# A change to a kernel

A Trainium2 kernel in raw Bass. Each change is traced through the code before it is run; then its result is given, and at the end why.

## The inputs

From the reference program:

~~~python
D_MODEL = 2048
BATCH = 1
SEQ = 256
DEPTH = 2
PLE_DIM = 256
EPS = 1e-6
RW_HEAD_DIM = 64
RW_WIDTH = D_MODEL // 4
RW_HEADS = RW_WIDTH // RW_HEAD_DIM
RW_DECAY_RANK = 32
RW_AAA_RANK = 32
RW_GATE_RANK = 96
RW_LN_EPS = 64e-5
RW_COLS = 3 * RW_WIDTH + RW_DECAY_RANK + RW_AAA_RANK + RW_GATE_RANK
GD_HEAD_DIM = 128
GD_WIDTH = 3 * D_MODEL // 8
GD_HEADS = GD_WIDTH // GD_HEAD_DIM
GD_CONV = 5
GD_CHUNK = 64
GD_COLS = 4 * GD_WIDTH + 4 * GD_HEADS
ML_V_DIM = 128
ML_QK_DIM = 64
ML_WIDTH = D_MODEL - RW_WIDTH - GD_WIDTH
ML_HEADS = ML_WIDTH // ML_V_DIM
ML_CHUNK = 64
ML_GATE_CAP = 15.0
ML_COLS = 2 * ML_HEADS * ML_QK_DIM + 2 * ML_WIDTH + 4 * ML_HEADS
N_IN = RW_COLS + GD_COLS + ML_COLS
D_FF = 11 * D_MODEL // 4
FFN_CONV = 3
kernel_name = "hybrid_rwkv7_gdn_mlstm_encoder"
~~~

The reference program's inputs, by name, type and shape:

~~~text
x: float32 [1, 256, 2048]
p: float32 [2, 1, 256, 256]
norm_mix: float32 [2, 2048]
w_in: float32 [2, 2048, 7120]
rw_shift_mu: float32 [2, 2, 1696]
rw_w0: float32 [2, 2, 512]
rw_w2: float32 [2, 2, 32, 512]
rw_a0: float32 [2, 2, 512]
rw_a2: float32 [2, 2, 32, 512]
rw_g2: float32 [2, 96, 512]
rw_k_k: float32 [2, 512]
rw_k_a: float32 [2, 512]
rw_r_k: float32 [2, 8, 64]
rw_ln_g: float32 [2, 512]
rw_ln_b: float32 [2, 512]
gd_conv_w: float32 [2, 5, 2304]
gd_a_log: float32 [2, 2, 6]
gd_dt_bias: float32 [2, 2, 6]
gd_norm_g: float32 [2, 128]
ml_i_bias: float32 [2, 2, 6]
ml_f_bias: float32 [2, 2, 6]
ml_norm_g: float32 [2, 768]
w_out: float32 [2, 2048, 2048]
norm_ffn: float32 [2, 2048]
w_up: float32 [2, 2048, 11264]
ffn_conv_w: float32 [2, 3, 11264]
ffn_conv_b: float32 [2, 11264]
w_down: float32 [2, 5632, 2048]
norm_ple: float32 [2, 2048]
w_ple_gate: float32 [2, 2048, 2048]
w_ple_proj: float32 [2, 256, 2048]
norm_final: float32 [2048]
~~~

## The kernel

This version passes the check below. Parts that the changes do not touch are left out, as marked.

~~~python
from contextlib import ExitStack
import math
import concourse.bass as bass
from concourse import mybir
from concourse.bass import ds
F32 = mybir.dt.float32
F32R = mybir.dt.float32r
BF16 = mybir.dt.bfloat16
I16 = mybir.dt.int16
ALU = mybir.AluOpType
ACT = mybir.ActivationFunctionType
AX_X = mybir.AxisListType.X
# ... lines 13 to 17 left out
def trunk(nc, x, p, norm_mix, w_in, rw_shift_mu, rw_w0, rw_w2, rw_a0, rw_a2, rw_g2, rw_k_k, rw_k_a,
# ... lines 19 to 32 left out
    GP, MP = GH // 2, MH // 2
    TAPS, FTAPS = gd_conv_w.shape[1], ffn_conv_w.shape[1]
    FF = w_down.shape[1]
    FT = FF // P
# ... lines 37 to 60 left out
    NO = D // 512
# ... lines 62 to 70 left out
    OUT_SLOTS = 2 * NO
# ... lines 72 to 85 left out
    with ExitStack() as ctx:
        def mono(ap, k=None):
            return ap.rearrange("p a c -> p (a c)")
# ... lines 89 to 106 left out
        UA = at("UA", [P, KT - 4, T], u_place + 8192)
# ... lines 108 to 116 left out
        ones = sb("ones", [P, P])
# ... lines 118 to 124 left out
        epsb = sb("epsb", [P, 4])
# ... lines 126 to 130 left out
        pin = mono(heads[:, PT:PT + NT * PLE // P, :]).rearrange("p (t c) -> p t c", t=NT)
# ... lines 132 to 158 left out
        KB = [at(f"KB{d}", [P, 2, T], u_place + 2048 * d) for d in range(2)]
# ... lines 160 to 188 left out
        ewg = [UA[:, 2 + 2 * j:4 + 2 * j, :] for j in range(2)]
# ... lines 190 to 193 left out
        msq = mono(KB[1][:, :, :]).rearrange("p (k c) -> p k c", c=P)
# ... lines 195 to 204 left out
        ps = [ctx.enter_context(nc.psum_tensor(f"ps{i}", [P, 512], F32)) for i in range(8)]
        NAMES = """consts masks h_in rows_in mixp_in pin_in proj_in nf_in mixp_free w2_in mln_in
# ... lines 207 to 211 left out
            gd_sp gd_ln gd_gl gd_cum gd_cumc gd_exp gd_silu gd_sq gd_ssq gd_rn gd_vt gd_vtc gd_qk gd_kt gd_ktc gd_sc
            gd_gb gd_arg gd_d gd_dm gd_rhs gd_u gd_uf gd_state gd_s0 gd_ks gd_rs gd_us gd_usc gd_y
            gd_ss gd_rstd gd_done
            ml_x ml_tanh ml_f ml_ln ml_g ml_rt ml_rows ml_back ml_backc ml_expm ml_sig ml_in ml_sc ml_mb ml_arg ml_d
            ml_dm ml_p ml_num ml_numc ml_ss ml_rstd ml_done
            yt_psum yt_hi yt_ready wo_evac wo_added up_glow up_gsum up_gact up_gconv up_silu up_vlow up_vsum up_vact up_vconv up_done p_turned pt_ready ple_psum ple_sig
            fin_out0 fin_out1 out_done""".split()
        S = {n: sem(n) for n in NAMES}
# ... lines 220 to 260 left out
        def mixer_params(L):
# ... lines 262 to 264 left out
            for i, src in enumerate((gd_dt_bias, gd_a_log, ml_i_bias, ml_f_bias)):
# ... lines 266 to 288 left out
        def _(sp):
# ... lines 290 to 307 left out
            with sp.Fori(0, DEPTH) as L:
                base = sp.snap(L * SL)
                gated = sp.snap(L * NU + (NU + 1))
                for i, b in enumerate(blocks):
# ... lines 312 to 321 left out
                for g in range(GP + 1):
                    for i in range(NO):
                        for j, k in enumerate(OUT_ROWS[g]):
# ... lines 325 to 362 left out
        def _(pool):
# ... lines 364 to 366 left out
            for dst, v in ((ones[:], 1.0), (one_h[:], 1.0), (ident[:], 0.0), (headones[:], 0.0), (prow, 0.0),
                           (epsb[:, 0:1], EPS), (epsb[:, 1:2], RW_LN_EPS), (epsb[:, 2:3], 1.0)):
# ... lines 369 to 381 left out
            sel(incl[0][:], ones[:], ALU.is_ge, 0, [[1, P]], -1)
            sel(incl[1][:], ones[:], ALU.is_ge, 0, [[-1, P]], 1)
# ... lines 384 to 406 left out
            with pool.Fori(0, DEPTH) as L:
                base = pool.snap(L * SL)
                def rw_products(c):
# ... lines 410 to 415 left out
                    for d in range(2):
                        pool.tensor_tensor(KB[d][:, 0, :], ch[:, 5 - 5 * d, :], k_, ALU.mult)
                        pool.tensor_tensor(KB[d][:, 1, :], ch[:, 4, :], swa[c][:, 1, d, :], ALU.mult)
                    pool.drain()
                    pool.tensor_tensor(ch[:, 3, :], KB[0][:, 0, :], KB[1][:, 0, :], ALU.add)
                    pool.drain()
                    pool.tensor_tensor(ch[:, 3, :], ch[:, 3, :], ch[:, 2, :], ALU.mult).then_inc(S["rw_cf"], 1)
                    for d in range(2):
                        pool.wait_ge(S["rw_exp"], n2 + (d + 1))
                        pool.tensor_tensor(KB[d][:, :, :], KB[d][:, :, :], bmid(ew[d][:, 1, :], 2), ALU.mult)
# ... lines 426 to 439 left out
                o2 = mono(OL[:, 0:2, :], 2)
# ... lines 441 to 481 left out
                def add_partial(count, i):
                    pool.wait_ge(S["wo_evac"], count + (i + 1))
                    hh = H[:, :, 512 * (i % NO):512 * (i % NO) + 512]
                    pool.tensor_tensor(hh, hh, partial[i % 2][:, :, :], ALU.add).then_inc(S["wo_added"], 1)
                for i in range(GP):
                    n = pool.snap(L * (2 * GP) + i * 2)
                    sg = pool.snap(base + i * OUT_SLOTS)
                    ng = pool.snap(L * (GP * NO) + i * NO)
                    if i:
                        pool.wait_ge(S["gd_ss"], L * GP + i)
                        split_lo(sg, SL_OUT)
                        pool.wait_ge(S["gd_arg"], pool.snap(n * 2) + 1)
                        split_lo(sg, SL_OUT + 1)
# ... lines 495 to 502 left out
                    if i:
                        add_partial(ng, -2)
                        split_lo(sg, SL_OUT + 2)
                    split_lo(sg, SL_OUT + 3)
                    if i:
                        add_partial(ng, -1)
                    split_lo(sg, SL_OUT + 4)
                    add_partial(ng, 0)
                    split_lo(sg, SL_OUT + 5)
# ... lines 512 to 519 left out
                    split_lo(sg, SL_OUT + 6)
                    split_lo(sg, SL_OUT + 7)
                    add_partial(ng, 1)
                pool.wait_ge(S["yt_ready"], L * 8 + (2 * GP + 2))
                add_partial(ng, 2)
                add_partial(ng, 3)
# ... lines 526 to 534 left out
        def _(pe):
# ... lines 536 to 541 left out
            def mm(o_, a, b, start, stop):
                return pe.matmul(o_, a, b, start=start, stop=stop, skip_group_check=True)
# ... lines 544 to 554 left out
            def turn_params(banks):
                for j in range(PT):
                    last = turn(ps[banks[j // 4]][:, (j % 4) * P:(j % 4 + 1) * P], prow[:, j, :])
# ... lines 558 to 575 left out
            def keep_busy(bank=3):
                mm(ps[bank][:, 0:T], one_h[:, :], lev[0][:, 0:4, :], True, True)
            def keep_quarters_busy(bank=3):
                for half in HALVES:
                    mm(ps[bank][half, 0:T], one_h[half, half], lev[0][half, 0:4, :], True, True)
            def rw_norms(c, n, banks=(1, 5)):
                pe.wait_ge(S["rw_sq"], n + 1)
                mm(ps[banks[0]][:, 0:T], headones[:], ch[:, 2, :], True, True).then_inc(S["rw_ssq"], 1)
                for j, matrix in enumerate((ident, centre)):
                    for t in range(NT):
                        last = mm(ps[banks[1]][:, j * T + t * P:j * T + (t + 1) * P], zrw[:, c + 2 * RC, t * P:(t + 1) * P], matrix[:],
# ... lines 587 to 593 left out
            def rw_strict(c, n2):
                for d in range(2):
                    pe.wait_ge(S["rw_ops"], n2 + (d + 1))
                    for h in range(2):
                        for t in range(NT):
                            hp = slice(64 * h, 64 * h + 64)
                            last = mm(ps[4 * d + h][:, t * P:(t + 1) * P], KB[d][hp, 1, t * P:(t + 1) * P],
                                      ARC[c % 2][d][hp, t, 0, :], True, True)
                    last.then_inc(S["rw_nt"], 1)
            def rw_scores(c, d):
                for h in range(2):
                    for t in range(NT):
                        hp = slice(64 * h, 64 * h + 64)
                        last = mm(ps[4 * d + 2 - h][:, t * T:(t + 1) * T], KB[d][hp, 0, t * P:(t + 1) * P],
# ... lines 608 to 660 left out
            def turn_chunk(q, g, bank):
                pe.wait_ge(S["h_chunk"], q)
                for t in range(NT):
                    for c in range(4):
                        last = turn(ps[bank + t][:, c * P:(c + 1) * P], H[:, t, (4 * g + c) * P:(4 * g + c + 1) * P])
# ... lines 666 to 670 left out
            for L in range(DEPTH):
                base = pe.snap(L * SL)
                hq = L * (3 * NO)
                def turn_scales(q, bank):
                    pe.wait_ge(S["rstd_ready"], q)
                    for t in range(NT):
                        last = mm(ps[bank][:, t * P:(t + 1) * P], small[:, 4 + t:5 + t].to_broadcast([P, P]), ident[:], True, True)
                    last.then_inc(S["rep_psum"], 1)
                nb = pe.snap(L * NB)
                def lora(c, banks):
                    for j in range(2):
                        for d in range(2):
                            last = mm(ps[banks[j]][:, d * T:(d + 1) * T], w2sb[RD * j:RD * (j + 1), d, c * P:(c + 1) * P],
# ... lines 684 to 708 left out
                for i, (kind, b, c0, tiles) in enumerate(blocks):
# ... lines 710 to 742 left out
                def gate_sums():
# ... lines 744 to 748 left out
                    for t in range(NT):
                        last = mm(ps[5][:, 64 + 2 * GH * t:64 + 2 * GH * (t + 1)], ones[:], gates[:, 0, t, :], True, True)
                    last.then_inc(S["gd_cum"], 1)
                def rw_pair(c, more):
# ... lines 753 to 758 left out
                    def output_scores():
                        if c:
                            pe.wait_ge(S["rw_yc"], n)
                        for d in range(2):
                            pe.wait_ge(S["rw_scc"], n8 + (d + 3))
                            for h in range(2):
                                for t in range(NT):
                                    hp = slice(64 * h, 64 * h + 64)
                                    last = mm(ps[4 * d + 1 + 2 * h][:, T * (1 - h) + t * P:T * (1 - h) + (t + 1) * P], KB[d][hp, 1, t * P:(t + 1) * P],
                                              ar[d][hp, t, 1, :], True, True)
                            last.then_inc(S["rw_sc"], 1)
                    def keys_turned():
                        for d in range(2):
                            pe.wait_ge(S["rw_scc"], n8 + (d + 5))
                            F = FIRST[d]
                            for j in range(2):
                                last = turn(ps[4 * d + 3][:, T + j * P:T + (j + 1) * P], KB[d][:, j, F * P:(F + 1) * P])
# ... lines 776 to 873 left out
                def ml_pair(n, n2, stage):
                    if stage == 1:
                        pe.wait_ge(S["ml_in"], n + 1)
                        for d in range(2):
                            for h in range(2):
                                last = mm(ps[4 * d + 3][:, h * T:(h + 1) * T], small[mh, 8 + h:9 + h].to_broadcast([MH, P]),
                                          mrow[d], True, True)
                            last.then_inc(S["ml_mb"], 1)
                    if stage == 2:
                        pe.wait_ge(S["ml_arg"], n2 + 2)
                        for h in range(2):
                            hp = slice(64 * h, 64 * h + 64)
                            for j in range(NT):
                                last = mm(ps[4 * h + 3][:, j * T:(j + 1) * T], KB[0][hp, 1, j * P:(j + 1) * P],
                                          KB[0][hp, 0, :], True, True)
                        last.then_inc(S["ml_sc"], 1)
                    if stage in (4, 5):
                        d = stage - 4
                        if d == 0:
                            pe.wait_ge(S["ml_p"], n2 + 2)
                        else:
                            pe.wait_ge(S["ml_numc"], n2 + 1)
                        for h in range(2):
                            for t in range(NT):
                                js = [j for j in range(NT) if (j <= t if d == 0 else j >= t)]
                                for j in js:
                                    last = mm(ps[4 * h + 3][:, t * (P + 1):(t + 1) * (P + 1)],
                                              ml_flat(d)[:, h, j, t * P:(t + 1) * P], V1[:, j, h, 0:P + 1], j == js[0],
                                              j == js[-1])
                        last.then_inc(S["ml_num"], 1)
                def ml_back():
                    pe.wait_ge(S["ml_rows"], L + 1)
                    for j, rowt in enumerate((TN[0], TT[0])):
                        rr = mono(rowt[0:MH, :, :], 4)
# ... lines 908 to 912 left out
                def turn_out(g):
# ... lines 914 to 916 left out
                    else:
                        pe.wait_ge(S["gd_done"], L * GP + g)
                        pe.wait_ge(S["wo_evac"], L * (GP * NO) + (NO * g - 1))
                        cols = [c0 + T * (g - 1) + P * c for c0 in (RW, RW + GW) for c in range(2)]
                    for t in range(NT):
                        for c, col in enumerate(cols):
                            last = turn(ps[(1, 5)[t]][:, c * P:(c + 1) * P], YB[:, t, col:col + P])
                        last.then_inc(S["yt_psum"], 1)
                def out_slot(g, s, banks=OUT_BANKS):
                    i, j = divmod(s, 2)
                    if s == 0:
                        pe.wait_ge(S["yt_ready"], L * 8 + (2 * g + 2))
                    if g < GP and s in (2, 4):
                        pe.wait_ge(S["wo_evac"], L * (GP * NO) + (NO * g + s // 2))
                    slot = SL_OUT + OUT_SLOTS * g + s
                    slot_wait(base, slot)
                    for t in range(NT):
                        for kk in range(KS):
                            c = KS * j + kk
# ... lines 936 to 951 stand in the diff
                                o_ = slice((2 * h + t) * P, (2 * h + t + 1) * P)
                                row = (8 if j else 0) + 2 * t + d
                                last = mm((ps[2 + d] if j else ps[4 * d])[:, o_], gs[:, row, h:h + 1].to_broadcast([P, P]), ident[:],
                                          True, True)
                        last.then_inc(S["gd_gb"], 1)
                    decays(0, 0)
                    if i:
# ... lines 959 to 964 stand in the diff
                    pe.wait_ge(S["gd_rn"], n + 1)
                    if i == 0:
                        turn_out(i)
                    pe.wait_ge(S["gd_qk"], n + 1)
                    for h in range(2):
# ... lines 970 to 975 stand in the diff
                    last.then_inc(S["gd_vt"], 1)
                    if i:
                        turn_out(i)
                    pe.wait_ge(S["gd_arg"], pe.snap(n2 * 2) + 4)
                    for h in range(2):
                        for t in range(NT):
                            last = turn(ps[3][:, (2 * h + t) * P:(2 * h + t + 1) * P], AR[h][:, t, 0, :])
                    last.then_inc(S["gd_kt"], 1)
                    out_slot(i, 0)
                    def before_t():
                        pe.wait_ge(S["gd_vtc"], n + 1)
                        pe.wait_ge(S["gd_ktc"], n + 1)
                    invert(m2, lambda d, j: scores[d][:, 2, j, :], {lv: lambda lv=lv: ml_pair(n, n2, lv) for lv in (1, 2, 4, 5)},
                           {(0, "x", 1): lambda: out_slot(i, 1), (0, "t", 0): before_t, (2, "t", 0): lambda: out_slot(i, 2),
# ... lines 990 to 1011 left out
                        for j in range(2):
                            for h in range(2):
                                last = mm(ps[4 * d + 2][:, (2 * j + h) * P:(2 * j + h + 1) * P], AR[h][:, B, j, :],
                                          S0g[d][:, h, :], True, True)
                        last.then_inc(S["gd_ks"], 1)
                    for d in range(2):
                        B = 1 - FIRST[d]
                        pe.wait_ge(S["gd_rs"], n2 + (d + 1))
                        for h in range(2):
                            last = mm(ps[4 * d][:, (2 + h) * P:(3 + h) * P], TT[d][:, 2 * h + B, :], rf[d][:, h, :], True, True)
                        last.then_inc(S["gd_us"], 1)
                    for d in range(2):
                        B = 1 - FIRST[d]
                        pe.wait_ge(S["gd_usc"], n2 + (d + 1))
                        for h in range(2):
# ... lines 1027 to 1032 stand in the diff
                pe.wait_ge(S["wo_evac"], L * (GP * NO) + GP * NO)
                for s in range(OUT_SLOTS):
                    if s > 1 and s % 2:
                        turn_chunk(hq + (NO + s // 2), s // 2 - 1, 2 * (s // 2 - 1))
                    out_slot(GP, s, [(2 * i, 2 * i + 1) for i in range(NO)])
                def up_block(n, la, g, opening=False):
                    pe.wait_ge(S["up_vsum" if g else "up_gsum"], n + 1)
                    if opening and g:
                        pe.wait_ge(S["rep_ready"], L * 2 + 2)
                    for k in range(KSLOTS):
                        slot = SL_UP + KSLOTS * g + k
                        if opening and g == 0 and k == 1:
                            turn_chunk(hq + 2 * NO, NO - 1, 2 * (NO - 1))
                        if opening and g == 0 and k % 2 == 0:
                            pe.wait_ge(S["ut_ready"], L * 24 + (8 + max(4, k + 2)))
# ... lines 1048 to 1106 left out
        def _(act):
            act.wait_ge(S["consts"], 1)
            def a(o_, i_, f, **kw):
                return act.activation(o_, i_, f, **kw)
# ... lines 1111 to 1118 left out
            def rms(q):
# ... lines 1120 to 1123 left out
                return a(small[:, 2:2 + NT], small[:, 0:NT], ACT.Sqrt, scale=1.0 / D, bias=epsb[:, 0:1])\
                    .then_inc(S["rms_ready"], 1)
            def ready_logs():
                act.preload_act_table_set("natural_log")
            def ready_exps():
                act.preload_act_table_set("exp_and_others")
            def rsqrt(o_, i_, scale, bias):
                a(o_, i_, ACT.Ln, scale=scale, bias=bias)
# ... lines 1132 to 1138 left out
            def rw_factors(c):
                for d in range(2):
                    last = a(ch[:, 5 - 5 * d, :], swa[c][:, 1, d, :], ACT.Identity,
                      scale=par[:, rows["k_a"] + c:rows["k_a"] + c + 1], bias=k_a1[:, c:c + 1])
                return last
            def rw_norms(c, n, logs, exps, banks=(1, 5)):
                if logs:
                    act.wait_ge(S["rw_ssq"], n + 1)
                    a(ch[:, 3, :], ps[banks[0]][:, 0:T], ACT.Ln, bias=epsb[:, 0:1])
                    if c > 1:
                        act.wait_ge(S["rw_var"], n - 1)
                        a(st[:, 2, :], st[:, 1, :], ACT.Ln, scale=1.0 / 64, bias=epsb[:, 1:2])
                    ready_exps()
                if exps:
# ... lines 1153 to 1160 left out
                    for j, turned in enumerate((Vr, Vm)):
                        last = a(mono(turned[c % 2], 2), ps[banks[1]][:, j * T:(j + 1) * T], ACT.Copy)
                    last.then_inc(S["rw_vtc"], 1)
            def rw_decays(c, n2, d):
                act.wait_ge(S["rw_cs"], n2 + (d + 1))
                for t in range(NT):
                    a(ew[d][:, 1, t * P:(t + 1) * P], up_to[d][:, t, :], ACT.Exp, scale=KAPPA, bias=mid[d][:, 5 + t:6 + t])
                act.drain()
                for t in range(NT):
                    a(sums[d][:, t, :], sums[d][:, t, :], ACT.Exp, scale=-KAPPA, bias=mid[d][:, t:t + 1])
# ... lines 1171 to 1173 left out
            def t1(m2, between=None):
                ml = act.snap(m2 * LEV)
                ms = act.snap(m2 * SMALL)
                for lv in range(LEV):
# ... lines 1178 to 1182 left out
                    for d in range(2):
# ... lines 1184 to 1189 left out
                        if lv < SMALL:
                            last = a(mono(TTb[d]), ps[4 * d + 2][:, 0:2 * P], ACT.Copy)
# ... lines 1192 to 1205 left out
            def turned_hi(psum_sem, hi_sem, q8, row=None, groups=range(4), first=0):
                for g in groups:
                    for t in range(NT):
                        act.wait_ge(S[psum_sem], q8 + (2 * g + t + 1))
                        bank = third(ps[(first + 2 * g) % 8 + t][:, :], 4)
                        if row is None:
                            last = a(uhi[:, 4 * g:4 * g + 4, t * P:(t + 1) * P], bank, ACT.Copy)
                        for c in range(4 if row is not None else 0):
                            k = 4 * g + c
                            last = a(uhi[:, k, t * P:(t + 1) * P], bank[:, c, :], ACT.Copy, scale=par[:, row + k:row + k + 1])
                        last.then_inc(S[hi_sem], 1)
            for i in range(NO - 1):
                squares(0, i, mono(XS[1][:, :, :]))
# ... lines 1219 to 1223 left out
            for L in range(DEPTH):
# ... lines 1225 to 1246 left out
                def lora(c, banks):
                    act.wait_ge(S["lora_psum"], L * 4 + (c + 1))
                    for j, nm in enumerate(("w0", "a0")):
                        for d in range(2):
                            col = rows[nm] + RC * d + c
                            last = a(swa[c][:, j, d, :], ps[banks[j]][:, d * T:(d + 1) * T], ACT.Sigmoid, bias=par[:, col:col + 1])
# ... lines 1253 to 1281 left out
                def centre(i):
# ... lines 1283 to 1286 left out
                    for c, w in enumerate(tiles):
# ... lines 1288 to 1296 left out
                for i, (kind, b, c0, tiles) in enumerate(blocks):
                    end = SL_IN + KSLOTS * (i + 1)
                    for k in range(1, KSLOTS + 1):
# ... lines 1300 to 1302 left out
                        if i == 0 and k == 4:
                            squares(act.snap(L * (3 * NO)), NO - 1, mono(XS[1][:, :, :]))
# ... lines 1305 to 1316 left out
                    for c, w in enumerate(tiles):
# ... lines 1318 to 1320 left out
                def gate_factors(lv):
                    if lv == 1:
# ... lines 1323 to 1326 left out
                        a(gx[:, 1, :, :], gx[:, 1, :, :], ACT.Ln, bias=epsb[:, 2:3]).then_inc(S["gd_ln"], 1)
                        act.wait_ge(S["ml_x"], L + 1)
                        a(gy[:, 1, :, :], gy[:, 0, :, :], ACT.Tanh, scale=1.0 / ML_GATE_CAP).then_inc(S["ml_tanh"], 1)
                    if lv == 3:
# ... lines 1331 to 1334 left out
                        a(fg, fg, ACT.Ln, bias=epsb[:, 2:3]).then_inc(S["ml_ln"], 1)
# ... lines 1336 to 1340 left out
                def rw_rstd(n):
                    act.wait_ge(S["rw_var"], n + 1)
                    rsqrt(st[:, 2, :], st[:, 1, :], 1.0 / 64, epsb[:, 1:2]).then_inc(S["rw_rstd"], 1)
                def rw_pair(c, more):
# ... lines 1345 to 1353 left out
                    def between_levels(lv):
                        if lv == 0:
# ... lines 1356 to 1361 left out
                            if more:
                                rw_keys(c + 1)
                                ready_logs()
                        if lv == 1:
                            for d in range(2):
                                act.wait_ge(S["rw_sc"], n6 + (d + 5))
                                a(mono(KBt[d][:, :, :], 2), ps[4 * d + 3][:, T:2 * T], ACT.Copy).then_inc(S["rw_scc"], 1)
# ... lines 1369 to 1380 left out
                    for src, dst, k, done in (("rw_u", uf, 0, "rw_uf"), ("rw_pv2", rf, 1, "rw_rf2"), ("rw_u2", uf, 1, "rw_uf2")):
                        for d in range(2):
                            bank = {"rw_u": ps[4 * d][:, 0:T], "rw_pv2": ps[4 * d + 2][:, 0:T], "rw_u2": ps[4 * d][:, T:2 * T]}[src]
                            act.wait_ge(S[src], n2 + (d + 1))
                            a(third(dst[d][:, k, :], 2), own(bank), ACT.Copy).then_inc(S[done], 1)
                for c in range(RC):
                    rw_pair(c, c < RC - 1)
                rw_rstd(act.snap(L * RC + (RC - 1)))
                def ml_pair(n2, lv):
                    if lv == 2:
                        for d in range(2):
                            act.wait_ge(S["ml_arg"], n2 + (d + 1))
                            a(ml_flat(d), ml_flat(d), ACT.Exp, scale=-1.0).then_inc(S["ml_d"], 1)
                def turned_out(q):
                    for t in range(NT):
                        act.wait_ge(S["yt_psum"], q + (t + 1))
                        a(yhi[:, :, t * P:(t + 1) * P], third(ps[(1, 5)[t]][:, :], 4), ACT.Copy).then_inc(S["yt_hi"], 1)
                def partial_out(ng, sg, i):
                    act.wait_ge(S["wo_added"], ng + (i - 1))
                    act.wait_ge(S["slot_done"], sg + (RING + SL_OUT + 2 * i + 2))
                    for t in range(NT):
                        last = a(partial[i % 2][:, t, :], ps[OUT_BANKS[i][t]][:, :], ACT.Copy)
# ... lines 1403 to 1412 stand in the diff
                    last.then_inc(S["gd_rn"], 1)
                for i in range(GP):
                    n = act.snap(L * GP + i)
                    n2 = act.snap(n * 2)
                    sg = act.snap(sl + i * OUT_SLOTS)
                    lg = act.snap(la + i * (16 * OUT_SLOTS // RING))
# ... lines 1419 to 1425 stand in the diff
                        a(mgates[:, 2, :, :], mgates[:, 1, :, :], ACT.Exp, scale=-1.0).then_inc(S["ml_expm"], 1)
                    n4 = act.snap(n2 * 2)
                    for d in range(2):
                        for j in range(2):
                            act.wait_ge(S["gd_arg"], n4 + (2 * d + j + 1))
                            a(scores[d][:, j, :, :], scores[d][:, j, :, :], ACT.Exp).then_inc(S["gd_d"], 1)
                        if d == 0:
                            turned_out(act.snap(L * 8 + i * 2))
                    act.wait_ge(S["gd_vt"], n + 1)
                    a(mono(Vt, 4), ps[2][:, :], ACT.Copy).then_inc(S["gd_vtc"], 1)
                    act.wait_ge(S["gd_kt"], n + 1)
                    a(mono(OT, 4), ps[3][:, :], ACT.Copy).then_inc(S["gd_ktc"], 1)
                    split_out(sg, lg, 3)
                    split_out(sg, lg, 4)
                    partial_out(ng, sg, 0)
                    split_out(sg, lg, 5)
                    def between_levels(lv):
                        ml_pair(n2, lv)
                        if lv == 2:
                            split_out(sg, lg, 6)
                        if lv == LEV - 2:
                            partial_out(ng, sg, 1)
                            split_out(sg, lg, 7)
                    t1(m2, between_levels)
                    split_out(sg, lg, 8)
                    for src, dst, lo, done in (("gd_u", ufg, 0, "gd_uf"), ("gd_us", KBt, T, "gd_usc")):
                        if src == "gd_us":
                            partial_out(ng, sg, 2)
                            ready_logs()
                            act.wait_ge(S["ml_ss"], n + 1)
                            rsqrt(st[:, 2, :], st[:, 1, :], 1.0 / P, epsb[:, 0:1]).then_inc(S["ml_rstd"], 1)
                        for d in range(2):
# ... lines 1458 to 1473 stand in the diff
                    split_out(sg, lg, 10)
                turned_out(act.snap(L * 8 + 2 * GP))
                hq, uq = act.snap(L * (3 * NO) + NO), act.snap(L * 24 + 8)
                for i in range(NO):
                    first = SL_OUT + OUT_SLOTS * GP + 2 * i + AHEAD
                    split_hi(sl, la, first, first + 1)
                    if i:
                        squares(hq, i - 1, mono(XS[1][:, :, :]))
                    split_hi(sl, la, first + 1, first + 2)
                    if i:
                        turned_hi("ut_psum", "ut_hi", uq, rows["norm1"], (i - 1,))
                turned_hi("ut_psum", "ut_hi", uq, rows["norm1"], (NO - 1,))
                def up_centre(i, n, g):
                    if g == 0:
                        act.wait_ge(S["up_done"], n + 1)
                    act.wait_ge(S["up_vsum" if g else "up_gsum"], n + 2)
                    for c in range(4):
                        tap = rows["fconv"] + FTAPS // 2 * 2 * FT + FT * g + c
                        bias = rows["fbias"] + FT * g + c
                        last = a(up_buf(g)[:, c, :], up_raw(g)[:, c, :], ACT.Identity, scale=par[:, ds(i * 4 + tap, 1)],
                                 bias=par[:, ds(i * 4 + bias, 1)])
                    last.then_inc(S["up_vact" if g else "up_gact"], 1)
                def up_block(i, n, sli, lai, g, before):
                    first = SL_UP + KSLOTS * g + AHEAD
                    split_hi(sli, lai, first, first + 1)
                    if before is None:
                        squares(hq, NO - 1, mono(XS[1][:, :, :]))
# ... lines 1501 to 1530 left out
                for i in range(NO):
                    first = SL_DOWN + FT // KS * i + AHEAD
                    split_hi(sl, la, first if i else first + 2, first + TURN_SLOT)
                    if i:
                        squares(hq, i - 1, mono(scores[1][:, 0, :, :]))
                        turned_hi("ut_psum", "ut_hi", uq, rows["norm2"], (i - 1,))
                    split_hi(sl, la, first + TURN_SLOT, first + FT // KS)
                for i in range(NO):
                    end = SL_PLE + KSLOTS * (i + 1)
                    for k in range(KSLOTS):
# ... lines 1541 to 1543 left out
                        if i == 0 and k == 3:
                            squares(hq, NO - 1, mono(XS[1][:, :, :]))
# ... lines 1546 to 1550 left out
                    if i:
                        squares(act.snap(L * (3 * NO) + 3 * NO), i - 1, mono(XS[1][:, :, :]))
# ... lines 1553 to 1555 left out
                    for t in range(NT):
                        last = a(mono(TN[t][:, :, :], 4), ps[4 * (1 - i % 2) + t][:, :], ACT.Sigmoid, scale=small[:, 4 + t:5 + t])
                    last.then_inc(S["ple_sig"], 1)
            a(small[:, 10:11], epsb[:, 0:1], ACT.Sqrt)
            squares(3 * NO * DEPTH, NO - 1, mono(XS[1][:, :, :]))
# ... lines 1561 to 1566 left out
        def _(v):
# ... lines 1568 to 1594 left out
            def turned_lo(hi_sem, ready_sem, q8, row=None, groups=range(4), first=0):
                for g in groups:
                    for t in range(NT):
                        v.wait_ge(S[hi_sem], q8 + (2 * g + t + 1))
                        bank = third(ps[(first + 2 * g) % 8 + t][:, :], 4)
                        if row is None:
                            last = v.tensor_tensor(ulo[:, 4 * g:4 * g + 4, t * P:(t + 1) * P], bank,
                                                   uhi[:, 4 * g:4 * g + 4, t * P:(t + 1) * P].bitcast(F32), SUB)
                        for c in range(4 if row is not None else 0):
                            k = 4 * g + c
                            last = v.scalar_tensor_tensor(ulo[:, k, t * P:(t + 1) * P], bank[:, c, :], par[:, row + k:row + k + 1],
# ... lines 1606 to 1622 left out
            def invert_start(d, nt):
# ... lines 1624 to 1627 left out
                v.transpose(mono(TNb[d]), mono(TTb[d])).then_inc(S["inv_tn1"], 1)
            def invert(m2, between=None, before_last=None):
                ml = v.snap(m2 * LEV)
                for lv in range(LEV):
                    for d in range(2):
# ... lines 1633 to 1638 left out
                        else:
                            v.tensor_copy(mono(XSb[d][LATE[d], :, :]), ps[4 * d][LATE[d], 0:2 * P]).then_inc(S["inv_xs"], 1)
                    for d in range(2):
# ... lines 1642 to 1644 left out
                        if lv < SMALL:
                            v.transpose(mono(TNb[d]), ps[4 * d + 2][:, 0:2 * P]).then_inc(S["inv_tn"], 1)
# ... lines 1647 to 1676 left out
            for L in range(DEPTH):
# ... lines 1678 to 1702 left out
                def taps_of(i):
                    kind, b, c0, tiles = blocks[i]
                    groups = []
                    for c, w in enumerate(tiles):
# ... lines 1707 to 1718 left out
                for i, (kind, b, c0, tiles) in enumerate(blocks):
# ... lines 1720 to 1743 left out
                    if kind in BY_CHANNEL:
# ... lines 1745 to 1747 left out
                        for c, w in enumerate(tiles):
# ... lines 1749 to 1751 left out
                        if kind == "lora":
                            for c, w in enumerate(tiles):
# ... lines 1754 to 1802 left out
                def gd_prepare(i):
                    if i == 0:
                        v.wait_ge(S["gd_exp"], L + 1)
                        v.wait_ge(S["gd_silu"], L * 2 + 2)
                    q_, k_, v_ = (zgd[:, ds(i * 2 + GH * j, 2), :] for j in range(3))
                    v.tensor_copy(gs[:, :, :], gflat[:, :, ds(i * 2, 2)])
                    v.tensor_copy(chg, v_)
                    v.tensor_tensor(KB[0][:, :, :], q_, q_, MUL)
                    v.tensor_tensor(KB[1][:, :, :], k_, k_, MUL).then_inc(S["gd_sq"], 1)
# ... lines 1812 to 1815 left out
                def rw_start(n2):
                    for d in range(2):
                        v.wait_ge(S["rw_nt"], n2 + (d + 1))
                        v.tensor_copy(st[:, 3, d:d + 1], ps[4 * d][:, 0:1])
                        for h in range(2):
                            v.copy_predicated(mono(scores[d][:, 2, 2 * h:2 * h + 2, :]), mono(pred[d][:, :, :]).bitcast(I16),
                                              ps[4 * d + h][:, 0:T])
                        invert_start(d, scores[d][:, 2, :, :])
                def rw_pair(c, more):
# ... lines 1825 to 1855 left out
                    if not more:
                        gd_prepare(0)
# ... lines 1858 to 1869 left out
                lf_r, F_r, e_r, M_r, m_r = (mono(b_[0:MH, :, :], 4) for b_ in (XS[0], XS[1], TN[0], TN[1], TT[0]))
# ... lines 1871 to 1888 left out
                def ml_pair(i, n, n2, stage):
                    if stage == 0:
                        v.wait_ge(S["ml_expm"], L + 1)
                        v.tensor_copy(mgs[:, :, :], mflat[:, :, ds(i * 2, 2)])
                        v.tensor_scalar(KB[0][:, 0, :], zmq[:, i, :], 64 ** -0.5, None, MUL)
                        v.tensor_copy(KB[0][:, 1, :], zmq[:, i + MP, :])
                        for j in range(NT):
                            v.tensor_copy(V1[:, j, :, 0:P], zmt[:, j, ds(i * T, T)].rearrange("p (h c) -> p h c", h=2))
                        v.tensor_copy(small[0:MH, 8:10], ident[0:MH, ds(i * 2, 2)]).then_inc(S["ml_in"], 1)
                    if stage == 1:
                        for d in range(2):
                            v.wait_ge(S["ml_mb"], n2 + (d + 1))
                            for h in range(2):
                                for j in range(NT):
                                    last = v.tensor_scalar(ml_flat(d)[:, h, j, :], ps[4 * d + 3][:, h * T:(h + 1) * T],
                                                           mgs[:, 2 * d + j, h:h + 1], 0.0, SUB, MAX)
                            last.then_inc(S["ml_arg"], 1)
                    if stage == 3:
                        v.wait_ge(S["ml_sc"], n + 1)
                        for d in range(2):
                            v.wait_ge(S["ml_dm"], n2 + (d + 1))
                            for h in range(2):
                                w = ml_flat(d)[:, h, :, :].rearrange("p j t -> p (j t)")
                                last = v.tensor_tensor(w, w, ps[4 * h + 3][:, :], MUL)
                            last.then_inc(S["ml_p"], 1)
                    if stage in (4, 5):
                        d = stage - 4
                        v.wait_ge(S["ml_num"], n2 + (d + 1))
                        nd = [ps[4 * h + 3][:, 0:2 * (P + 1)].rearrange("p (t c) -> p t c", t=2) for h in range(2)]
                        for h in range(2):
                            v.tensor_scalar(st[:, 3, 2 * h:2 * h + 2], nd[h][:, :, P], -1.0, None, MUL)
                        v.drain()
                        for h in range(2):
                            v.tensor_tensor(st[:, 0, 2 * h:2 * h + 2], nd[h][:, :, P], st[:, 3, 2 * h:2 * h + 2], MAX)
                        v.drain()
                        for h in range(2):
                            v.tensor_tensor(st[:, 0, 2 * h:2 * h + 2], st[:, 0, 2 * h:2 * h + 2], mgs[:, 8 + 2 * d:10 + 2 * d, h], MAX)
                        v.drain()
                        v.reciprocal(st[:, 0, :], st[:, 0, :])
                        v.drain()
                        dst = OL if d == 0 else msq
                        for h in range(2):
                            last = v.tensor_tensor(dst[:, 2 * h:2 * h + 2, :], nd[h][:, :, 0:P], bc(st[:, 0, 2 * h:2 * h + 2], P), MUL)
                        last.then_inc(S["ml_numc"], 1)
# ... lines 1933 to 1940 left out
                for i in range(GP):
# ... lines 1942 to 1945 left out
                    def exponents(d, j):
                        v.wait_ge(S["gd_gb"], n4 + (2 * d + j + 1))
                        for h in range(2):
                            for t in range(NT):
                                u = 2 * h + t
                                last = v.tensor_scalar(scores[d][:, j, u, :], ps[2 + d if j else 4 * d][:, u * P:(u + 1) * P],
                                                       gs[:, 8 + 2 * t + d, h:h + 1], 0.0, SUB, MIN)
                        last.then_inc(S["gd_arg"], 1)
                    def masked_scores(d, j):
                        v.wait_ge(S["gd_dm"], n4 + (2 * j + d + 1))
                        for h in range(2):
                            pp = ps[6 + h][:, :].rearrange("p (t j c) -> p t j c", t=2, j=2)
                            o_, mask = scores[d][:, 2 + j, 2 * h:2 * h + 2, :], scores[d][:, j, 2 * h:2 * h + 2, :]
                            if j:
                                v.tensor_tensor(o_, pp[:, :, 1, :], mask, MUL)
                            else:
                                v.scalar_tensor_tensor(o_, pp[:, :, 0, :], -1.0, mask, MUL, MUL)
# ... lines 1963 to 1972 stand in the diff
                        v.tensor_tensor(AR[h][:, :, 0, :], third(kh, 2), third(ewg[1][:, h, :], 2), MUL)
# ... lines 1974 to 1979 stand in the diff
                    turned_out(v.snap(L * 8 + i * 2))
                    v.wait_ge(S["gd_sc"], n + 1)
                    for d in range(2):
                        masked_scores(d, 0)
                        v.drain()
                        v.tensor_tensor(scores[d][:, 2, :, :], scores[d][:, 2, :, :], bmid(ident[:, :], 4), ADD)
                        invert_start(d, scores[d][:, 2, :, :])
                    invert(m2, lambda lv: lv and ml_pair(i, n, n2, lv), products)
                    v.wait_ge(S["gd_vtc"], n + 1)
                    v.wait_ge(S["gd_ktc"], n + 1)
                    for d in range(2):
                        F = FIRST[d]
                        v.wait_ge(S["inv_t"], m2 * LEV + (2 * LEV - 1 + d))
                        for h in range(2):
# ... lines 1994 to 1996 left out
                        v.scalar_tensor_tensor(gs[:, 4 + d:8 + d:2, :], gs[:, 20 + d:24:2, :], -1.0, gs[:, 12 + d:16:2, :], MUL, MUL)\
                            .then_inc(S["gd_rhs"], 1)
                    v.drain()
                    v.tensor_tensor(OL, OL, msq, ADD)
                    head_squares("ml", msq)
                    for d in range(2):
                        v.wait_ge(S["gd_state"], n2 + (d + 1))
                        v.tensor_copy(mono(S0g[d], 2), ps[4 * d + 2][:, 0:T]).then_inc(S["gd_s0"], 1)
                    for d in range(2):
                        B = 1 - FIRST[d]
                        v.wait_ge(S["gd_ks"], n2 + (d + 1))
                        for h in range(2):
                            v.scalar_tensor_tensor(rf[d][:, h, :], ps[4 * d + 2][:, h * P:(h + 1) * P], gs[:, 4 + 2 * B + d, h:h + 1],
                                                   TN[d][:, 2 * h + B, :], MUL, ADD)
# ... lines 2011 to 2016 stand in the diff
                             lambda t: zmt[:, t, ds(i * T + MW, T)].rearrange("p (h c) -> p h c", h=2), RW + GW)
                    o4 = OL.rearrange("p (h t) c -> p h t c", h=2)
                    v.drain()
                    for d in range(2):
                        v.wait_ge(S["gd_y"], n2 + (d + 1))
                        if d == 0:
                            v.tensor_copy(mono(OL, 4), ps[3][:, :])
                        else:
                            v.tensor_tensor(mono(OL, 4), mono(OL, 4), ps[7][:, :], ADD)
                        v.drain()
# ... lines 2027 to 2034 stand in the diff
                        split_lo(sl, SL_OUT + OUT_SLOTS * GP, SL_OUT + OUT_SLOTS * GP + 1)
                        gd_out(i)
                v.drain().then_inc(S["mixp_free"], 1)
                turned_out(v.snap(L * 8 + 2 * GP))
                split_lo(sl, SL_OUT + OUT_SLOTS * GP + 1, SL_OUT + OUT_SLOTS * GP + AHEAD)
                v.wait_ge(S["wo_added"], L * (GP * NO) + (GP * NO + 2))
                uq = v.snap(L * 24 + 8)
                for i in range(NO):
                    first = SL_OUT + OUT_SLOTS * GP + 2 * i + AHEAD
                    if i:
                        add_residual(i - 1, first - AHEAD, sl)
                    split_lo(sl, first, first + 2)
                    if i:
                        turned_lo("ut_hi", "ut_ready", uq, rows["norm1"], (i - 1,))
# ... lines 2049 to 2104 left out
                for i in range(NO):
# ... lines 2106 to 2121 left out
                    for t in range(NT):
                        s_ = mono(TN[t][:, :, :], 4)
                        v.tensor_tensor(s_, s_, ps[4 * (1 - i % 2) + 2 + t][:, :], MUL)
                    v.drain()
                    for t in range(NT):
                        hh = H[:, t, 512 * i:512 * i + 512]
                        last = v.tensor_tensor(hh, hh, mono(TN[t][:, :, :], 4), ADD)
# ... lines 2129 to 2160 left out
~~~

## The check

Each version is built for the chip and then run in the instruction-level simulator with its race detector on. The run must end, and the outputs must be finite and agree with the reference within bounds. A version can fail by a data race, a semaphore race, a deadlock, NaN or inf, wrong values, a read of memory that it has not written, or a refusal by the build. The simulator fills memory that was never written with NaN and refuses most reads of bytes that still belong to an earlier tile.

## Change 1, to the kernel above

~~~diff
--- before.py
+++ after.py
@@ -936,16 +936,17 @@
                             last = product(ps[banks[i][t]][:, :], (yhi[:, c, t * P:(t + 1) * P], ylo[:, c, t * P:(t + 1) * P]),
                                            wparts(slot, kk, 0, 512), c == 0, c == 3)
                     last.then_inc(S["slot_done"], 1)
+                def squared_sums(n, banks):
+                    pe.wait_ge(S["gd_sq"], n + 1)
+                    for j, bank in enumerate(banks):
+                        last = mm(ps[bank][:, :], ones[:], mono(KB[j][:, :, :], 2), True, True)
+                    last.then_inc(S["gd_ssq"], 1)
                 for i in range(GP):
                     n = pe.snap(L * GP + i)
                     n2 = pe.snap(n * 2)
                     m2 = pe.snap(L * (2 * (RC + GP)) + (i * 2 + 2 * RC))
-                    pe.wait_ge(S["gd_sq"], n + 1)
-                    if i:
-                        pe.wait_ge(S["wo_evac"], L * (GP * NO) + (NO * i - 1))
-                    for j, bank in enumerate((7, 5)):
-                        last = mm(ps[bank][:, :], ones[:], mono(KB[j][:, :, :], 2), True, True)
-                    last.then_inc(S["gd_ssq"], 1)
+                    if i == 0:
+                        squared_sums(n, (7, 5))
                     def decays(d, j):
                         for h in range(2):
                             for t in range(NT):
@@ -959,6 +960,8 @@
                         pe.wait_ge(S["wo_evac"], L * (GP * NO) + NO * i)
                     decays(0, 1)
                     decays(1, 0)
+                    if i:
+                        pe.wait_ge(S["gd_ss"], L * GP + i)
                     decays(1, 1)
                     if i == 0:
                         ml_back()
@@ -970,6 +973,7 @@
                         for t in range(NT):
                             last = mm(ps[6 + h][:, t * T:(t + 1) * T], AR[h][:, t, 0, :], AR[h][:, t, :, :], True, True)
                     last.then_inc(S["gd_sc"], 1)
+                    pe.wait_ge(S["gd_arg"], pe.snap(n2 * 2) + 2)
                     for h in range(2):
                         for t in range(NT):
                             last = turn(ps[2][:, (2 * h + t) * P:(2 * h + t + 1) * P], chg[:, h, t * P:(t + 1) * P])
@@ -1027,6 +1031,9 @@
                             j = 2 * h + B
                             last = mm(ps[4 * d + 3][:, j * P:(j + 1) * P], scores[d][:, 3, j, :], KBt[d][:, h, :], True, True)
                         last.then_inc(S["gd_y"], 1)
+                    if i < GP - 1:
+                        pe.wait_ge(S["wo_evac"], L * (GP * NO) + (NO * (i + 1) - 1))
+                        squared_sums(pe.snap(n + 1), (1, 5))
                     for s in range(6, OUT_SLOTS):
                         out_slot(i, s)
                 turn_out(GP)
@@ -1403,10 +1410,10 @@
                     last.then_inc(S["wo_evac"], 1)
                 def split_out(sg, lg, slot):
                     split_hi(sg, lg, SL_OUT + slot, SL_OUT + slot + 1)
-                def square_logs(n):
+                def square_logs(n, banks=(1, 5)):
                     act.wait_ge(S["gd_ssq"], n + 1)
                     for j in range(2):
-                        a(mono(ewg[j], 2), ps[(7, 5)[j]][:, :], ACT.Ln, bias=epsb[:, 0:1])
+                        a(mono(ewg[j], 2), ps[banks[j]][:, :], ACT.Ln, bias=epsb[:, 0:1])
                 def norms():
                     for j in range(2):
                         last = a(ewg[j], ewg[j], ACT.Exp, scale=-0.5)
@@ -1419,7 +1426,7 @@
                     ng = act.snap(L * (GP * NO) + (i * NO + 2))
                     m2 = act.snap(L * (2 * (RC + GP)) + (i * 2 + 2 * RC))
                     if i == 0:
-                        square_logs(n)
+                        square_logs(n, (7, 5))
                         act.drain()
                         norms()
                         act.wait_ge(S["ml_backc"], L + 1)
@@ -1458,16 +1465,16 @@
                             act.wait_ge(S[src], n2 + (d + 1))
                             a(mono(dst[d][:, :, :], 2), ps[4 * d][:, lo:lo + T], ACT.Copy).then_inc(S[done], 1)
                     split_out(sg, lg, 9)
-                    if i < GP - 1:
-                        partial_out(ng, sg, 3)
                     ready_logs()
                     if i < GP - 1:
                         square_logs(act.snap(n + 1))
+                        act.drain()
+                        norms()
+                        ready_logs()
+                        partial_out(ng, sg, 3)
                     act.wait_ge(S["gd_ss"], n + 1)
                     a(st[:, 2, :], st[:, 1, :], ACT.Ln, scale=1.0 / P, bias=epsb[:, 0:1])
                     act.drain()
-                    if i < GP - 1:
-                        norms()
                     a(st[:, 2, :], st[:, 2, :], ACT.Exp, scale=-0.5).then_inc(S["gd_rstd"], 1)
                     if i == GP - 1:
                         partial_out(ng, sg, 3)
@@ -1963,10 +1970,11 @@
                     def products():
                         for d in range(2):
                             masked_scores(d, 1)
-                    v.wait_ge(S["gd_ssq"], n + 1)
-                    ml_pair(i, n, n2, 0)
-                    exponents(0, 0)
-                    exponents(0, 1)
+                    if i == 0:
+                        v.wait_ge(S["gd_ssq"], n + 1)
+                        ml_pair(i, n, n2, 0)
+                        exponents(0, 0)
+                        exponents(0, 1)
                     v.wait_ge(S["gd_rn"], n + 1)
                     for h in range(2):
                         kh, qh = zgd[:, i * 2 + (GH + h), :], zgd[:, i * 2 + h, :]
@@ -1974,6 +1982,9 @@
                         last = v.scalar_tensor_tensor(AR[h][:, :, 1, :], third(qh, 2), P ** -0.5, third(ewg[0][:, h, :], 2), MUL, MUL)
                     last.then_inc(S["gd_qk"], 1)
                     if i:
+                        exponents(0, 0)
+                        exponents(0, 1)
+                        ml_pair(i, n, n2, 0)
                         gd_out(i - 1)
                     exponents(1, 0)
                     exponents(1, 1)
@@ -2011,6 +2022,9 @@
                             last = v.tensor_scalar(XS[d][:, 2 + h, :], ps[4 * d + 2][:, (2 + h) * P:(3 + h) * P],
                                                    gs[:, 12 + 2 * B + d, h:h + 1], None, MUL)
                         last.then_inc(S["gd_rs"], 1)
+                    if i < GP - 1:
+                        v.drain()
+                        gd_prepare(i + 1)
                     v.wait_ge(S["ml_sig"], L * 3 + 3)
                     v.wait_ge(S["mln_in"], L * 16 + 16)
                     head_out(i, n, "ml", lambda h: bmid(mln[:, ds(i * T + h * P, P)], 2),
@@ -2027,8 +2041,6 @@
                         ob = o4[:, :, 1 - FIRST[d], :]
                         v.tensor_tensor(ob, ob, XS[d][:, 2:4, :], ADD)
                         v.drain()
-                    if i < GP - 1:
-                        gd_prepare(i + 1)
                     head_squares("gd", OT)
                     if i == GP - 1:
                         v.wait_ge(S["lo_ready"], sl + (RING + SL_OUT + OUT_SLOTS * GP))
~~~

### Trace

1. Hunks in order, with GP=3, NO=4, OUT_SLOTS=8, NT=2, n=3L+i.
 - PE `squared_sums(n, banks)`: reads KB[0], KB[1], writes two banks, increments `gd_ssq`. At the top of the loop only i=0 calls it, with (7, 5).
 - PE: `gd_ss >= 3L+i` before `decays(1, 1)` (ps[3]) for i>0.
 - PE: `gd_arg >= 4n+2` before the turn of chg into ps[2].
 - PE: after `gd_y`, for i<2, wait `wo_evac >= 12L+4i+3`, then the sums of pair i+1 into (1, 5), before out slots 6 and 7.
 - ACT: `square_logs` takes banks; `norms` (`gd_rn`) moves ahead of `partial_out(ng, sg, 3)` and the `gd_ss` wait.
 - Vector: for i>0 the `gd_ssq` wait goes; exponents(0, *) and `ml_pair(.., 0)` follow the AR writes.
 - Vector: `gd_prepare(i + 1)` moves from after the `gd_y` reads to after `gd_rs`, behind a drain. It writes gs, chg, KB[0], KB[1] and increments `gd_sq`.

2. Counts of `gd_sq` and `gd_ssq`. At L=0: i=0 waits `gd_sq >= 1`, gives `gd_ssq`=1. The end of i=0 calls `squared_sums(1, ..)`: waits `gd_sq >= 2`, gives 2. The end of i=1 waits for 3, gives 3. The end of i=2 calls nothing. At L=1, i=0 waits for 4. ACT waits for 1 at i=0, then n+2 at the ends of i=0 and i=1. All agree; each semaphore has one producing engine.

3. Is the old start wait on `gd_sq` missed by `decays` for i>0, which reads gs? `squared_sums(n+1)` on the same PE queue waited for `gd_sq >= n+2`, and `gs` is written earlier in that same `gd_prepare`, on Vector's FIFO, several instructions before the incrementing one. Covered.

4. Banks 1 and 5 as the new target. Out pair 2 of block i is evacuated at count 12L+4i+3, the new wait. Earlier turned-output contents were read by ACT and Vector before `yt_ready`, on which `out_slot(i, 0)` waits. After the sums, `out_slot(i, 6)` follows with no wait on ACT's logs. Could pair 3 use bank 1 or 5? `OUT_BANKS` is left out. The version before wrote bank 5 after `wo_evac >= 4i-1` only, with pair 3 possibly not evacuated, so bank 5 cannot belong to pair 3 in a passing kernel. Bank 1 is not excluded by that line; but `turn_out` writes (1, 5) with the same 4g-1 wait, and the 4i wait stands just before `decays(0, 1)`, which writes ps[2]. That fits pair 3 at 2 with another bank, not proven for 1.

5. Next overwrite of 1 and 5 is `turn_out(i+1)`. PE has waited `gd_rn >= n+1` before it, and ACT increments that after both Ln reads. Closed by `pe.wait_ge(S["gd_rn"], n + 1)`.

6. Banks 3 and 7. `gd_y` writes ps[3] and ps[7]; Vector reads them, formerly before `gd_prepare`. Now `gd_sq` says nothing about those reads. First rewriter of ps[3] is `decays(1, 1)`, after `gd_ss >= 3L+i`, which `head_squares("gd", OT)` of i-1 gives after both reads. For i=1, L=0: waits for 1, right. ps[7] is rewritten by `gd_sc`, later on PE. Closed.

7. Banks 0, 4, 2, 6. `decays(0, 0)` writes ps[0]: ACT's last read is in `gd_usc`, awaited before `gd_y`. ps[4] likewise. ps[2] and ps[6] were read by Vector before the second `gd_rs`; PE waited for that at `gd_us`. Pair 3's evacuation is covered by the kept 4i wait before `decays(0, 1)`.

8. Exponents after AR. `exponents(0, 1)` reads ps[2]; formerly `gd_qk` implied it was done. Now `gd_qk` comes first, so the turn of chg into ps[2] needs its own wait. `gd_arg` is 4n+2 exactly after exponents(0, 0) and (0, 1). The added wait is right. ps[3] and ps[4] keep the 4n+4 wait.

9. KB[0] for i>0: PE reads the squares, then `ml_pair(.., 0)` overwrites it. The `gd_ssq` wait is gone, but `gd_rn >= n+1` comes from ACT after it waited `gd_ssq >= n+1`. Ordered transitively. The later `msq` writes into KB[1] are behind the same wait.

10. Early `gd_prepare(i+1)`. gs: last Vector reads are the rf and XS scalings just above; the post-`gd_y` lines use OL and XS. chg: PE turned it at `gd_vt`, long consumed since `gd_vtc` was awaited. KB[0]: PE read it for `ml_sc`, awaited in stage 3. KB[1] is msq: `v.tensor_tensor(OL, OL, msq, ADD)` and `head_squares("ml", msq)` come first. The Trainium skill warns in its VectorE page that the pipeline flush does not make a dependent access on the same engine safe; the added `v.drain()` stands between. `head_out(.., "ml", ..)` now runs after KB[1] holds squares that PE reads. Its body is left out; its arguments name no msq. Aliases of chg are also left out.

11. ewg is UA[:, 2:6], now written by ACT while Vector may still be reading XS and OL. OL was already live across these writes, since `gd_out(i-1)` read it after `gd_rn`. XS[1] serves as scratch for `squares` while input blocks are being multiplied, which speaks against lying in the u region. KBt, scores and TT reads by PE precede `gd_ssq`, and the TensorE page states that matmuls complete in program order. yhi, still read by slots 6 and 7: at i=0 ACT wrote yhi without ordering against Vector's read of ewg, so an overlap would already have raced.

12. Deadlock. At the end of i, PE needs `wo_evac` 4i+3. ACT gives it in `partial_out(.., 2)`, before `gd_usc`, which PE has already passed. PE needs `gd_sq`; Vector gives it before waiting on `gd_y`. ACT waits for `gd_ssq`, needing only those. Then ACT's `partial_out(3)` needs slot 7, after the sums on PE, and Pool's addition of pair 1, which Pool's block i does before its next `gd_ss` wait. Had `partial_out(3)` stayed first there would still be no cycle. Vector's `head_out("ml")` needs `ml_rstd`, given before `gd_usc`.

13. Next block. Vector waits `gd_rn` first, given already. It then gives `gd_qk` and exponents up to 4n+2, before `gd_out(i-1)`, which needs `gd_rstd`: ACT gets there after `gd_ss`, which Vector gave. PE's vt turn needs 4n+2 only, then `turn_out(i)` needs `gd_done`, which `gd_out(i-1)` gives. PE's decays need 4i of `wo_evac`; ACT gives that after slot 7. Pool waits `gd_ss`, then `gd_arg` 4n+1. No cycle.

14. Order of values: st[:, 2, :] for gd is written by ACT only after `gd_ss`, hence after Vector's ml output read it. `ml_in` comes later but PE asks for it only within inversion level 1. Fine.

15. Weighing. No printed line shows a fault. The riskiest new access is the rewrite of ps[3] after the early `gd_sq`, closed by `pe.wait_ge(S["gd_ss"], L * GP + i)`; the vt turn into ps[2] is closed by the added `gd_arg` wait. Left unseen are `OUT_BANKS[3]`, the body of `head_out` and the placement of chg. The forecast is a pass.

Verdict before the run: it passes the check (chance of passing: 80 in 100).

### Result

The version passed the check. It also gave the right result on a Trainium2 chip.

## Why change 1 passed

A near version failed with a data race:

~~~text
RaceCondition: Single-core race (core 0)
WRITE(gs_82) without proper synchronization with prior op READ(gs_82) which is DVE instruction #730, but this WRITE is only synchronized with DVE instructions through #729.
Prior Instruction I-23355 : DVE TensorScalarPtr wait:S[gd_ks]>=1 out=[dt.float32@rf0_109_set:[[256, 128], [1, 128]]] in=[dt.float32@ps2_set:[[512, 128], [1, 128]], dt.float32@gs_82_set+12:[[48, 128], [1, 1]], dt.float32@TN0_92_set+128:[[512, 128], [1, 128]]] op0=AluOpType.mult reverse0=False op1=AluOpType.add reverse1=False apply_transpose=False is_tensor_scalar_addr=False is_scalar_tensor_tensor=True is_tensor_tensor_scan=False negate_second_output=False 
[cut]
~~~

From that version to this one:

~~~diff
--- before.py
+++ after.py
@@ -974,4 +974,5 @@
                             last = mm(ps[6 + h][:, t * T:(t + 1) * T], AR[h][:, t, 0, :], AR[h][:, t, :, :], True, True)
                     last.then_inc(S["gd_sc"], 1)
+                    pe.wait_ge(S["gd_arg"], pe.snap(n2 * 2) + 2)
                     for h in range(2):
                         for t in range(NT):
@@ -2023,4 +2024,5 @@
                         last.then_inc(S["gd_rs"], 1)
                     if i < GP - 1:
+                        v.drain()
                         gd_prepare(i + 1)
                     v.wait_ge(S["ml_sig"], L * 3 + 3)
~~~

The easiest place to break is `gd_prepare(i + 1)`, moved up behind the `gd_rs` block. It starts with `v.tensor_copy(gs[:, :, :], ...)`, which rewrites all of gs. Just before it, Vector still reads gs as a scalar: `gs[:, 4 + 2 * B + d, h:h + 1]` for rf and `gs[:, 12 + 2 * B + d, h:h + 1]` for XS. The added `v.drain()` keeps the two apart.

The near version lacks that drain. Its message names a DVE read at gs offset 12, with `wait:S[gd_ks]>=1`. With two columns per row that is row 6, column 0: B=1, d=0, h=0, the first rf instruction of pair 0 in layer 0. The write is synchronized only through #729, and the read is #730. The message is cut before it names the writer; the gs copy in `gd_prepare(1)` is likely. The rule, that queue order alone does not clear a write after a read on Vector, comes from the message. The VectorE page measures only read-after-write.

Before the change, `gd_prepare` followed the `gd_y` loop, which ends in `v.drain()`.

The other differing line, `gd_arg >= 4n+2`, holds the turn into ps[2] until `exponents(0, 1)` has read it. That follows from the code; its absence alone is not run. The early rewrite of ps[3] is held by the `gd_ss` wait.

The trace in hindsight. The forecast was right. Step 10 decided it: it put the gs reads just above the moved call and named "the added `v.drain()`" as what stands between. It cited the skill's read-after-write warning, while the printed case is a write after a read. Step 8 closed the other differing line with the right count, 4n+2. Steps 4 and 5 rested on the unseen `OUT_BANKS`, step 10 on the body of `head_out` and the place of chg, and step 11 on guesses about the placement of ewg against XS and yhi. The pass shows that none of these made a fault the check reports. The correct result on the chip is a separate observation of one outcome.

To carry over. When a block that overwrites a small scalar tile is moved up behind Vector instructions that read that tile as a scalar operand, look for a drain or a wait between the last read and the first write. Count the semaphore again for each bank whose old protection depended on the former order.
